# Gated spatial-mixing and causal-convolution layer step with layer norms

A Trainium2 kernel in Tile, and a series of changes to it. Each change is traced through the code, then its result is given.

The kernel walks a Python-unrolled list of half-steps over four column groups; group `SG` carries the 32 sample columns as well as 512 prompt columns. Each step loads and splits weights into float32r high and low parts, runs `mm_f` or `mm_t` on TensorE into banks of tag "g", and finished results are evacuated with ScalarE and VectorE into tiles of tags "t", "A", "S" and "r". The prompt convolution takes its first tap on ScalarE and the rest on VectorE, with accumulators in tag "c", while the spatial gating is queued by `ev_v` through `at` as `spat` units and a closing `spat_affine` at later steps. Dependences follow the order in which the code issues reads and writes of each tile, and a tile whose tag has no free slot waits until every access of an earlier tile is finished. Group 3's second output half is done by `tail_o` after the loop.

## The reference

~~~python
import jax, jax.numpy as jnp
from jax import lax
import numpy as np
D_MODEL = 1024
BATCH = 1
SEQ = 2048
DEPTH = 1
DEC_BATCH = 1
DEC_SEQ = 32
PAST_LEN = 4096
CHUNK = 64
D_MIX = D_MODEL
W_A = D_MIX // 2
W_B = D_MIX - W_A
H_A = 8
DH_A = W_A // H_A
A_CHUNK = 128
H_B = 8
CONV_K = 31
CONV_STATE = CONV_K - 1
D_IN = 3 * W_A + 3 * W_B
ALPHA = (2 * DEPTH) ** 0.25
BETA = (8 * DEPTH) ** -0.25
LN_EPS = 1e-5
kernel_name = "hymba_gmlp_conformer_stream_step"
def layer_norm(x, g, b):
    xf = x.astype(jnp.float32)
    mu = jnp.mean(xf, axis=-1, keepdims=True)
    var = jnp.mean(jnp.square(xf - mu), axis=-1, keepdims=True)
    y = (xf - mu) * lax.rsqrt(var + LN_EPS)
    return (y * g.astype(jnp.float32) + b.astype(jnp.float32)).astype(x.dtype)
def spatial_gating(v, ws, bias):
    bsz, L, _ = v.shape
    lc = min(L, A_CHUNK)
    n = L // lc
    mask = jnp.tril(jnp.ones((lc, lc), dtype=bool))
    ws_m = jnp.where(mask[None], ws[:, :lc, :lc], jnp.zeros((), ws.dtype))
    vr = v.reshape(bsz, n, lc, H_A, DH_A)
    s = jnp.einsum('hqk,bnkhc->bnqhc', ws_m, vr)
    s = s + jnp.transpose(bias[:, :lc])[None, None, :, :, None]
    return s.reshape(bsz, L, W_A)
def depthwise_causal_conv(hist, a, w, b):
    full = jnp.concatenate([hist, a], axis=1)
    out = lax.conv_general_dilated(full, w[:, None, :].astype(full.dtype), window_strides=(1,),
                                   padding='VALID', dimension_numbers=('NWC', 'WIO', 'NWC'),
                                   feature_group_count=W_B)
    return out + b, full[:, -CONV_STATE:]
def layer(x, conv_hist, w_in, a_ln_g, a_ln_b, a_ws, a_bias, b_conv_w, b_conv_b,
          b_ln_g, b_ln_b, w_out, post_ln_g, post_ln_b):
    h = jnp.einsum('bsd,de->bse', x, w_in)
    u, v, ga, bv, bg, gb = jnp.split(
        h, [W_A, 2 * W_A, 3 * W_A, 3 * W_A + W_B, 3 * W_A + 2 * W_B], axis=-1)
    u = jax.nn.gelu(u, approximate=False)
    v = layer_norm(jax.nn.gelu(v, approximate=False), a_ln_g, a_ln_b)
    y_a = u * spatial_gating(v, a_ws, a_bias) * jax.nn.silu(ga)
    a = bv * jax.nn.sigmoid(bg)
    c, new_hist = depthwise_causal_conv(conv_hist, a, b_conv_w, b_conv_b)
    y_b = jax.nn.silu(layer_norm(c, b_ln_g, b_ln_b)) * jax.nn.silu(gb)
    y = jnp.einsum('bse,ed->bsd', jnp.concatenate([y_a, y_b], axis=-1), w_out)
    x_new = layer_norm(ALPHA * x + y, post_ln_g, post_ln_b)
    return x_new, new_hist, v
def setup_inputs(seed: int = 0) -> dict:
    key = jax.random.key(seed)
    ks = jax.random.split(key, 16)
    f32 = jnp.float32
    nrm = lambda k, s: jax.random.normal(k, s, dtype=f32)
    return {
        "x_prompt": nrm(ks[0], (BATCH, SEQ, D_MODEL)),
        "x_sample": nrm(ks[1], (DEC_BATCH, DEC_SEQ, D_MODEL)),
        "cache_conv": 0.5 * nrm(ks[2], (DEPTH, DEC_BATCH, CONV_STATE, W_B)),
        "w_in": nrm(ks[3], (DEPTH, D_MODEL, D_IN)) * D_MODEL ** -0.5,
        "a_ln_g": 1.0 + 0.02 * nrm(ks[4], (DEPTH, W_A)),
        "a_ln_b": 0.02 * nrm(ks[5], (DEPTH, W_A)),
        "a_ws": nrm(ks[6], (DEPTH, H_A, A_CHUNK, A_CHUNK)) * (0.5 * A_CHUNK ** -0.5),
        "a_bias": 1.0 + 0.02 * nrm(ks[7], (DEPTH, H_A, A_CHUNK)),
        "b_conv_w": nrm(ks[8], (DEPTH, CONV_K, W_B)) * CONV_K ** -0.5,
        "b_conv_b": 0.02 * nrm(ks[9], (DEPTH, W_B)),
        "b_ln_g": 1.0 + 0.02 * nrm(ks[10], (DEPTH, W_B)),
        "b_ln_b": 0.02 * nrm(ks[11], (DEPTH, W_B)),
        "w_out": nrm(ks[12], (DEPTH, D_MIX, D_MODEL)) * (D_MIX ** -0.5 * BETA),
        "post_ln_g": 1.0 + 0.02 * nrm(ks[13], (DEPTH, D_MODEL)),
        "post_ln_b": 0.02 * nrm(ks[14], (DEPTH, D_MODEL)),
    }
def reference(x_prompt, x_sample, cache_conv, w_in, a_ln_g, a_ln_b, a_ws, a_bias,
              b_conv_w, b_conv_b, b_ln_g, b_ln_b, w_out, post_ln_g, post_ln_b):
    xp = x_prompt
    xs = x_sample
    zero_hist = jnp.zeros((x_prompt.shape[0], CONV_STATE, W_B), dtype=x_prompt.dtype)
    conv_p, conv_s, av_s = [], [], []
    for l in range(DEPTH):
        params = (w_in[l], a_ln_g[l], a_ln_b[l], a_ws[l], a_bias[l], b_conv_w[l], b_conv_b[l],
                  b_ln_g[l], b_ln_b[l], w_out[l], post_ln_g[l], post_ln_b[l])
        xp, hist_p, _ = layer(xp, zero_hist, *params)
        xs, hist_s, v_s = layer(xs, cache_conv[l].astype(xs.dtype), *params)
        conv_p.append(hist_p)
        conv_s.append(hist_s)
        av_s.append(v_s)
    new_conv_prompt = jnp.stack(conv_p)
    new_conv_sample = jnp.stack(conv_s)
    new_av_sample = jnp.stack(av_s)
    return (xp, xs, new_conv_prompt, new_conv_sample, new_av_sample)
_first_inputs = setup_inputs
def setup_inputs(seed=0):
    import zlib
    import numpy as np
    out = dict(_first_inputs(seed))
    spreads = {}
    factors = {'a_ln_g': 2.823,
     'a_ln_b': 2.764,
     'a_bias': 8.0,
     'b_conv_b': 8.0,
     'b_ln_g': 8.0,
     'b_ln_b': 8.0,
     'post_ln_g': 2.744,
     'post_ln_b': 2.873}
    for name, (base, spread) in spreads.items():
        noise = np.random.default_rng([zlib.crc32(name.encode()), seed]).standard_normal(out[name].shape)
        drawn = base * np.exp(spread * noise) if base else spread * noise
        out[name] = __import__('jax').numpy.asarray(drawn.astype(out[name].dtype))
    for name, factor in factors.items():
        out[name] = (out[name] * factor).astype(out[name].dtype)
    return out
_narrow_inputs = setup_inputs
def setup_inputs(seed=0):
    out = dict(_narrow_inputs(seed))
    wider = {'a_ln_g': 3.18,
     'a_ln_b': 3.18,
     'a_bias': 5.83,
     'b_ln_g': 5.03,
     'b_ln_b': 4.97,
     'post_ln_g': 3.09,
     'post_ln_b': 3.09}
    for name, times in wider.items():
        mean = out[name].mean()
        out[name] = (mean + times * (out[name] - mean)).astype(out[name].dtype)
    return out
_drawn_inputs = setup_inputs
def setup_inputs(seed=0):
    import zlib
    import numpy as np
    out = dict(_drawn_inputs(seed))
    spreads = {}
    factors = {}
    for name, (base, spread) in spreads.items():
        noise = np.random.default_rng([zlib.crc32(name.encode()), seed]).standard_normal(out[name].shape)
        drawn = base * np.exp(spread * noise) if base else spread * noise
        out[name] = __import__('jax').numpy.asarray(drawn.astype(out[name].dtype))
    for name, factor in factors.items():
        out[name] = (out[name] * factor).astype(out[name].dtype)
    return out
~~~

## The kernel

This version passes the check below.

~~~python
from contextlib import ExitStack
import concourse.bass as bass
import concourse.tile as tile
from concourse import mybir
from concourse._compat import with_exitstack
F32 = mybir.dt.float32
F32R = mybir.dt.float32r
BF16 = mybir.dt.bfloat16
AF = mybir.ActivationFunctionType
ALU = mybir.AluOpType
MUL, ADD, SUB = ALU.mult, ALU.add, ALU.subtract
P = 128
D = 1024
NK = 8
W = 512
NS = 32
TAPS = 31
HIST = TAPS - 1
WMAX = W + NS
ALPHA = 2.0 ** 0.25
EPS = 1e-5
GCOL = [0, 512, 1056, 1568]
GW = [512, 544, 512, 512]
SG = 1
CONV = [36, 40, 40, 34]
CSHIFT = 10
LNSHIFT = 4
DELAY = 10
PM = 1
RL = 2
WL = 2
WARM = 7
FASTW = 8
PK = 0
PB = 0
SP = 8
SP0 = 6
SQ = 3
SD = 1.25
VB = 1
WPRI = -6
VW = {"a_g": 0, "a_b": 4, "c_b": 8, "b_g": 12, "b_b": 16, "cw": 20}
FT = {"u": 0, "ga": 4, "bv": 8, "bg": 12, "gb": 16}
@with_exitstack
def hymba_step_kernel(ctx, tc, xT, xn, xs_n, wall, wsT, abias, vecs, avec, post, cache,
                      y_p, y_s, nc_p, nc_s, nav):
    nc = tc.nc
    sb = ctx.enter_context(tc.tile_pool(name="sb", bufs=1))
    ps = ctx.enter_context(tc.tile_pool(name="ps", bufs=1, space=bass.MemoryType.PSUM))
    def when(t):
        tc.cur_priority = int(1000 * t) + 20000
    def tt(out, a, b, op):
        nc.vector.tensor_tensor(out, a, b, op=op)
    def stt(out, a, s, b, op0=MUL, op1=ADD):
        nc.vector.scalar_tensor_tensor(out, a, s, b, op0=op0, op1=op1)
    def gtt(out, a, b, op):
        nc.gpsimd.tensor_tensor(out, a, b, op=op)
    def act(out, in_, func, bias=0.0, scale=1.0):
        nc.scalar.activation(out, in_, func, bias=bias, scale=scale)
    def f(ap):
        return ap.bitcast(F32)
    def work(name):
        return sb.tile([P, WMAX], F32, name=name, tag="t", bufs=9)
    def bank(name):
        return ps.tile([P, W], F32, name=name, tag="g", bufs=6)
    def bcast(ap, n, count):
        return bass.AP(ap.tensor, ap.offset, [[0, n], [1, count]])
    def blocks(g):
        return [(0, 272), (272, 272)] if g == SG else [(0, 512)]
    def ttiles(g):
        r = [(P * t, P) for t in range(4)]
        return r + [(W, NS)] if g == SG else r
    steps = []
    first = {}
    def add(kind, g, i):
        first.setdefault((kind, g), len(steps))
        steps.append((kind, g, i, 0))
        steps.append((kind, g, i, 1))
    for g in range(4):
        if g == 0:
            for i in range(4):
                add("v", g, i)
        for i in range(4):
            add("bg", g, i)
            add("bv", g, i)
        if g > 0:
            for i in range(4):
                add("v", g, i)
        for i in range(4):
            add("u", g, i)
        if g > 0:
            for i in range(8):
                add("o", g - 1, i)
        for kind in ("ga", "gb"):
            for i in range(4):
                add(kind, g, i)
    for i in range(8):
        add("o", 3, i)
    NSTEP = len(steps)
    TAIL = first["o", 3]
    todo = {}
    cur = {"h": 0}
    def at(h, fn):
        assert h > cur["h"]
        todo.setdefault(h, []).append(fn)
    def chain(t, *fns):
        for j, fn in enumerate(fns):
            if fn is not None:
                when(t + j)
                fn()
    def widx(s):
        kind, g, i, half = s
        base = 20 if kind == "v" else 24 if kind == "o" else FT[kind]
        return 2 * (base + i) + half
    wraw, wsp, wdma = {}, {}, {}
    def load_w(h):
        if h < NSTEP and h not in wraw:
            t = sb.tile([P, W], F32, name=f"wr{h}", tag="wr", bufs=3)
            wdma[h] = nc.sync.dma_start(t, wall[widx(steps[h])])
            wraw[h] = t
    def split_w(h):
        if h < NSTEP and h not in wsp:
            r = wraw[h]
            if TAIL + 8 <= h:
                t = sb.tile([P, 2, WMAX], F32R, name=f"wt{h}", tag="xs", bufs=8)
                hi, lo = t[:, 0, :W], t[:, 1, :W]
            else:
                hi = sb.tile([P, W], F32R, name=f"wh{h}", tag="wh", bufs=4)
                lo = sb.tile([P, W], F32R, name=f"wl{h}", tag="wl", bufs=4)
            nc.scalar.copy(hi, r)
            if h < FASTW or TAIL + 8 <= h:
                tt(lo, r, f(hi), SUB)
            else:
                gtt(lo, r, f(hi), SUB)
            wsp[h] = (hi, lo)
    def after_w(fn, *a):
        with tc.issue_after(wdma[cur["h"] + WL].ins):
            fn(*a)
    xraw, xsp = {}, {}
    def load_x(g, k):
        t = sb.tile([P, WMAX], F32, name=f"xr{g}_{k}", tag="xr", bufs=4)
        nc.sync.dma_start(t[:, : GW[g]], xT[k, :, GCOL[g] : GCOL[g] + GW[g]])
        xraw[g, k] = t
    def split_x(g, k):
        t = sb.tile([P, 2, WMAX], F32R, name=f"xs{g}_{k}", tag="xs", bufs=8)
        r = xraw.pop((g, k))
        w = GW[g]
        nc.scalar.copy(t[:, 0, :w], r[:, :w])
        tt(t[:, 1, :w], r[:, :w], f(t[:, 0, :w]), SUB)
        xsp[g, k] = t
    when(-10)
    warm = ps.tile([P, W], F32, name="warm", tag="c", bufs=2)
    zero = sb.tile([P, W], BF16, name="zero", tag="t", bufs=9)
    nc.vector.memset(zero, 0.0)
    for j in range(WARM):
        nc.tensor.matmul(warm, zero[:, :P], zero, start=(j == 0), stop=(j == WARM - 1))
    load_w(0)
    split_w(0)
    x0 = sb.tile([P, WMAX], F32, name="xr0_0", tag="xr", bufs=4)
    t0 = sb.tile([P, 2, WMAX], F32R, name="xs0_0", tag="xs", bufs=8)
    for c0, c1 in ((0, P), (P, W)):
        nc.sync.dma_start(x0[:, c0:c1], xT[0, :, c0:c1])
        if c0 == 0:
            nc.vector.tensor_copy(t0[:, 0, c0:c1], x0[:, c0:c1])
        else:
            nc.scalar.copy(t0[:, 0, c0:c1], x0[:, c0:c1])
        tt(t0[:, 1, c0:c1], x0[:, c0:c1], f(t0[:, 0, c0:c1]), SUB)
    xsp[0, 0] = t0
    for j in range(1, 4):
        load_w(j)
        load_x(0, j)
        split_w(j)
        split_x(0, j)
    ones = sb.tile([P, P], F32R, name="ones")
    nc.vector.memset(f(ones), 1.0 / W)
    one1 = sb.tile([P, P], F32R, name="one1")
    nc.vector.memset(f(one1), 1.0)
    epst = sb.tile([P, 1], F32, name="epst")
    nc.vector.memset(epst, EPS)
    mhalf = sb.tile([P, 8], F32, name="mhalf")
    nc.vector.memset(mhalf, -0.5)
    hist = sb.tile([P, 4, HIST], F32, name="hist")
    nc.vector.tensor_copy(hist.rearrange("p a b -> p (a b)"), warm[:, : 4 * HIST])
    vec = sb.tile([P, 144], F32, name="vec")
    Asm = sb.tile([P, 4, HIST + NS], F32, name="Asm")
    pgb = sb.tile([P, 2, D], F32, name="pgb")
    wt = sb.tile([P, 8, 2, P], F32R, name="wt")
    Bc = sb.tile([P, 4, P], F32, name="Bc")
    def col(name, i):
        o = VW[name] + i
        return vec[:, o : o + 1]
    setup = {}
    def setup_loads():
        nc.sync.dma_start(vec, vecs)
        wm = sb.tile([P, D], F32, name="wm", tag="r", bufs=5)
        nc.sync.dma_start(wm, wsT)
        bb = sb.tile([P, 4, P], F32, name="bb", tag="r", bufs=5)
        for two in range(2):
            src = bass.AP(abias.tensor, abias.offset + two * P, [[0, 64], [2 * P, 4], [1, P]])
            nc.sync.dma_start(bb[64 * two : 64 * two + 64], src)
        setup["wm"], setup["bb"] = wm.rearrange("p (h q) -> p h q", h=8), bb
    def setup_mask():
        wm = setup["wm"]
        nc.gpsimd.affine_select(wm, wm, pattern=[[0, 8], [1, P]], compare_op=ALU.is_ge,
                                fill=0.0, base=0, channel_multiplier=-1)
    def setup_hi():
        nc.scalar.copy(wt[:, :, 0, :], setup["wm"])
    def setup_lo():
        tt(wt[:, :, 1, :], setup["wm"], f(wt[:, :, 0, :]), SUB)
    def setup_bias():
        bb = setup["bb"]
        for h4 in range(2):
            p = bank(f"wsum{h4}")
            sl = slice(4 * h4, 4 * h4 + 4)
            nc.tensor.matmul(p, one1, wt[:, sl, 0, :], start=True, stop=False)
            nc.tensor.matmul(p, one1, wt[:, sl, 1, :], start=False, stop=True)
            for hh in range(4):
                pr, two = (4 * h4 + hh) // 2, hh % 2
                r = slice(64 * two, 64 * two + 64)
                stt(Bc[r, pr, :], p[r, hh * P : hh * P + P], col("a_b", pr)[r], bb[r, pr, :])
    psum = {}
    def mm_f(h):
        kind, g, i, half = steps[h]
        wh, wl = wsp.pop(h)
        bl = blocks(g)
        if half == 0:
            psum[0] = [bank(f"f{h}_{b}") for b in range(len(bl))]
        pt = psum[0]
        for kk in range(4):
            k = 4 * half + kk
            hk = wh[:, kk * P : kk * P + P]
            lk = wl[:, kk * P : kk * P + P]
            x = xsp[g, k]
            for part in range(2):
                for b, (c0, w) in enumerate(bl):
                    nc.tensor.matmul(pt[b][:, :w], hk, x[:, part, c0 : c0 + w],
                                     start=(k == 0 and part == 0), stop=False)
            for b, (c0, w) in enumerate(bl):
                nc.tensor.matmul(pt[b][:, :w], lk, x[:, 0, c0 : c0 + w],
                                 start=False, stop=(k == NK - 1))
        return [(pt[b], c0, w) for b, (c0, w) in enumerate(bl)]
    def mm_t(h, stat):
        kind, g, i, half = steps[h]
        wh, wl = wsp.pop(h)
        k = (2 * i + half) % NK
        tl = ttiles(g)
        if k == 0:
            psum[1] = [bank(f"t{h}_{t}") for t in range(len(tl))]
        pt = psum[1]
        hl = stat(k)
        hi, lo = hl[:, 0, :], hl[:, 1, :]
        for t, (c0, m) in enumerate(tl):
            st, en = (k == 0), (k == NK - 1)
            if m == NS:
                if k == 0:
                    psum[2] = sb.tile([P, NK, 2 * NS], F32R, name=f"ss{h}", tag="t", bufs=9)
                both = psum[2][:, k, :]
                nc.scalar.copy(both.rearrange("p (a b) -> p a b", a=2), f(hl[:, :, c0 : c0 + m]))
                nc.tensor.matmul(pt[t][: 2 * m], both, wh, start=st, stop=False)
                nc.tensor.matmul(pt[t][: 2 * m], both, wl, start=False, stop=en)
                continue
            nc.tensor.matmul(pt[t][:m], hi[:, c0 : c0 + m], wh, start=st, stop=False)
            nc.tensor.matmul(pt[t][:m], hi[:, c0 : c0 + m], wl, start=False, stop=False)
            nc.tensor.matmul(pt[t][:m], lo[:, c0 : c0 + m], wh, start=False, stop=en)
        return [(pt[t], c0, m) for t, (c0, m) in enumerate(tl)]
    At = {}
    sig = {}
    def ev_bg(g, i, res):
        e = work(f"sg{g}_{i}")
        for p, c0, w in res:
            act(e[:, c0 : c0 + w], p[:, :w], AF.Sigmoid)
        sig[g, i] = e
        a = sb.tile([P, HIST + WMAX], F32, name=f"A{g}_{i}", tag="A", bufs=8)
        At[g, i] = a
        nc.scalar.copy(a[:, :HIST], hist[:, i, :])
    def ev_bv(g, i, res):
        e = sig.pop((g, i))
        a = At[g, i]
        for p, c0, w in res:
            wp = min(W, c0 + w) - c0
            tt(a[:, HIST + c0 : HIST + c0 + wp], p[:, :wp], e[:, c0 : c0 + wp], MUL)
            if c0 + w > W:
                tt(Asm[:, i, HIST:], p[:, wp:w], e[:, W:WMAX], MUL)
        nc.scalar.copy(hist[:, i, :], a[:, W : W + HIST])
        if i == 3:
            if g == 3:
                nc.sync.dma_start(nc_p, hist)
            if g == SG:
                nc.sync.dma_start(nc_s, Asm[:, :, NS:])
        if i % 2 == 1:
            conv_pair(g, i - 1)
    def conv_pair(g, i0):
        ii = (i0, i0 + 1)
        acc = {}
        h = cur["h"] + CSHIFT + (0 if i0 == 0 else CONV[g] / 2 - 4)
        when(h)
        for i in ii:
            acc[i] = ps.tile([P, W], F32, name=f"c{g}_{i}", tag="c", bufs=2)
            act(acc[i], At[g, i][:, :W], AF.Identity, bias=col("c_b", i), scale=col("cw", 31 * i))
        for j in range(1, TAPS):
            when(h + j * CONV[g] / 64)
            for i in ii:
                a = At[g, i]
                out = acc[i] if j < TAPS - 1 else a[:, HIST : HIST + W]
                stt(out, a[:, j : j + W], col("cw", 31 * i + j), acc[i])
        if g == SG and i0 == 2:
            for i in range(4):
                for t0 in (0, 16):
                    base = Asm[:, i, t0 : t0 + 46]
                    win = bass.AP(base.tensor, base.offset, [list(base.ap[0]), [1, 16], [1, TAPS]])
                    o = VW["cw"] + 31 * i
                    wv = vec[:, o : o + TAPS].unsqueeze(1).to_broadcast([P, 16, TAPS])
                    tmp = sb.tile([P, WMAX], F32, name=f"cs{i}_{t0}", tag="ls", bufs=4)
                    t3 = tmp[:, : 16 * TAPS].rearrange("p (a b) -> p a b", a=16)
                    tt(t3, win, wv, MUL)
                    c0 = HIST + W + t0
                    nc.vector.tensor_reduce(At[g, i][:, c0 : c0 + 16], t3,
                        axis=mybir.AxisListType.X, op=ADD)
                c0 = HIST + W
                nc.vector.tensor_scalar(At[g, i][:, c0 : c0 + NS],
                    At[g, i][:, c0 : c0 + NS], col("c_b", i), None, op0=ADD)
        if i0 == 2:
            ln_chain(g, h + CONV[g] / 2 - CSHIFT + LNSHIFT)
    def colsum(g, hl, nm):
        r = []
        for b, (c0, w) in enumerate(blocks(g)):
            p = ps.tile([P, W], F32, name=f"{nm}{g}_{b}", tag="c", bufs=2)
            nc.tensor.matmul(p[:, :w], ones, hl[0][:, c0 : c0 + w], start=True, stop=False)
            nc.tensor.matmul(p[:, :w], ones, hl[1][:, c0 : c0 + w], start=False, stop=True)
            r.append((p, c0, w))
        return r
    def ln_chain(g, h):
        w = GW[g]
        c = [At[g, i][:, HIST : HIST + w] for i in range(4)]
        s0, s1 = [sb.tile([P, WMAX], F32, name=f"ls{g}_{j}", tag="ls", bufs=4)[:, :w] for j in range(2)]
        hi, lo = [sb.tile([P, WMAX], F32R, name=f"lr{g}_{j}", tag="ls", bufs=4)[:, :w] for j in range(2)]
        def mean(*ii):
            if 0 in ii:
                mu.extend(colsum(g, (hi, lo), "mu"))
            for i in ii:
                for p, c0, bw in mu:
                    v = c[i][:, c0 : c0 + bw]
                    tt(v, v, p[:, :bw], SUB)
        mu = []
        def sq(t, i):
            act(t, c[i], AF.Square)
        def std():
            for p, c0, bw in colsum(g, (hi, lo), "var"):
                act(s0[:, c0 : c0 + bw], p[:, :bw], AF.Sqrt, bias=epst)
        def inv():
            nc.vector.reciprocal(s0, s0)
        def z(*ii):
            for i in ii:
                tt(c[i], c[i], s0, MUL)
        def sw(*ii):
            for i in ii:
                act(c[i], c[i], AF.Silu, bias=col("b_b", i), scale=col("b_g", i))
        def high(t):
            nc.scalar.copy(hi, t)
        def low(t):
            tt(lo, t, f(hi), SUB)
        chain(
            h,
            lambda: (tt(s0, c[0], c[1], ADD), tt(s1, c[2], c[3], ADD), tt(s0, s0, s1, ADD),
                     high(s0), low(s0)),
            lambda: (mean(0), sq(s0, 0), mean(1), sq(s1, 1), mean(2, 3), tt(s0, s0, s1, ADD),
                     sq(s1, 2)),
            lambda: (tt(s0, s0, s1, ADD), sq(s1, 3), tt(s0, s0, s1, ADD), high(s0), low(s0)),
            lambda: (std(), inv()),
            lambda: z(0, 1, 2, 3),
            lambda: sw(0, 1, 2, 3),
        )
    def split_y(g, k, src):
        w = GW[g]
        hi, lo = Y[g][:, k, 0, :w], Y[g][:, k, 1, :w]
        nc.scalar.copy(hi, src)
        gtt(lo, src, f(hi), SUB)
    S, Y = {}, {}
    waiting = [[], [], [], []]
    gu = {}
    def new_y(g):
        Y[g] = sb.tile([P, 8, 2, WMAX], F32R, name=f"y{g}", tag="y", bufs=1)
    def stat_tiles(g, nm, n):
        mv = sb.tile([P, 5, 2], F32, name=f"{nm}mv{g}", tag="mv", bufs=2)
        rs = sb.tile([P, 2, 5], F32, name=f"{nm}rs{g}", tag="rs", bufs=4)
        if n == 5:
            nc.gpsimd.memset(mv, 1.0)
        return mv, rs
    def add_eps(mv, rs, n):
        nc.vector.tensor_scalar(rs[:, 0, :n], mv[:, :n, 1], EPS, None, op0=ADD)
    def rsqrt(rs, n):
        gtt(rs[:, 0, :n], rs[:, 0, :n], mhalf[:, :n], ALU.pow)
    def neg_mean(mv, rs, n):
        nc.vector.scalar_tensor_tensor(rs[:, 1, :n], mv[:, :n, 0], -1.0,
            rs[:, 0, :n], op0=MUL, op1=MUL)
    def ev_v(g, res):
        n = len(res)
        mv, rs = stat_tiles(g, "v", n)
        gv = [work(f"gv{g}_{t}") for t in range(n)]
        for t, (p, c0, m) in enumerate(res):
            if m == NS:
                e = gv[t][:m, :W]
                nc.scalar.copy(e, p[m : 2 * m])
                tt(e, e, p[:m], ADD)
                act(e, e, AF.Gelu)
            else:
                act(gv[t][:m, :W], p[:m], AF.Gelu)
        sp = {}
        def stats():
            for t, (p, c0, m) in enumerate(res):
                st = sb.tile([P, 6], F32, name=f"vst{g}_{t}", tag="st", bufs=4)
                nc.vector.bn_stats(st[:m], gv[t][:m, :W])
                nc.vector.bn_aggr(mv[:m, t, :], st[:m])
            add_eps(mv, rs, n)
        def norm(t):
            m = res[t][2]
            e = gv[t][:m, :W]
            if t % 2 == 0:
                sp[t // 2] = [sb.tile([P, 8, 2, 64], F32R, name=f"v{x}{g}_{t}", tag=f"v{x}", bufs=VB)
                              for x in "hl"]
            act(e, e, AF.Identity, bias=rs[:m, 1, t : t + 1], scale=rs[:m, 0, t : t + 1])
            hi, lo = [x[:m, :, t % 2, :] for x in sp[t // 2]]
            e3 = e.rearrange("p (h c) -> p h c", h=8)
            nc.scalar.copy(hi, e3)
            gtt(lo, e3, f(hi), SUB)
        def spat(u, pr, two):
            ch = res[2 * u : 2 * u + 2]
            m, w = ch[0][2], 64 * len(ch)
            if (u, pr, two) == (0, 0, 0):
                S[g] = sb.tile([P, 4, WMAX], F32, name=f"S{g}", tag="S", bufs=1)
            p = bank(f"sp{g}_{u}_{pr}_{two}")
            for q in range(2):
                h = 2 * (pr + q) + two
                hi, lo = [x[:m, h, : len(ch), :] for x in sp[u]]
                o = p[:w, 256 * q : 256 * q + 256]
                nc.tensor.matmul(o, hi, wt[:m, h], start=True, stop=False)
                nc.tensor.matmul(o, lo, wt[:m, h], start=False, stop=True)
            p4 = p.rearrange("p (q a b) -> p q a b", q=2, a=2)
            for j, (_, c0, _) in enumerate(ch):
                r = slice(64 * j, 64 * j + 64)
                d = S[g][64 * two : 64 * two + 64, pr : pr + 2, c0 : c0 + m]
                nc.scalar.copy(d, p4[r, :, 0, :m])
                tt(d, p4[r, :, 1, :m], d, ADD)
        def spat_affine():
            for pr in range(4):
                s = S[g][:, pr, :W].rearrange("p (t q) -> p t q", t=4)
                b = Bc[:, pr, :].unsqueeze(1).to_broadcast([P, 4, P])
                stt(s, s, col("a_g", pr), b)
                if five:
                    s = S[g][:, pr, W:WMAX]
                    stt(s, s, col("a_g", pr), Bc[:, pr, :NS])
            gates, waiting[g] = waiting[g], None
            for fn in gates:
                fn()
        def new_av():
            m = NS
            ag = sb.tile([P, D], F32, name="ag", tag="r", bufs=5)
            nc.sync.dma_start(ag[:m], bcast(avec, m, D))
            o = gv[4][:m, :W]
            tt(o, o, ag[:m, :W], MUL)
            tt(o, o, ag[:m, W:], ADD)
            nc.sync.dma_start(nav, o)
        five = n == 5
        h = cur["h"]
        chain(
            h + 0.5,
            stats,
            lambda: (rsqrt(rs, n), neg_mean(mv, rs, n)),
            lambda: (norm(0), norm(1)),
            lambda: (norm(2), norm(3)),
            lambda: (norm(4), new_av()) if five else None,
        )
        units = [(u, pr, two) for u in range(3 if five else 2) for pr in (0, 2) for two in range(2)]
        for j, a in enumerate(units):
            at(h + int((SP0 if g == 0 else SP) + SD * j + (SQ if a[0] else 0)), lambda a=a: spat(*a))
        at(h + int((SP0 if g == 0 else SP) + SD * len(units) + SQ), spat_affine)
    def ev_u(g, i, res):
        e = work(f"u{g}_{i}")
        for p, c0, w in res:
            act(e[:, c0 : c0 + w], p[:, :w], AF.Gelu)
        gu[g, i] = e
    def ev_ga(g, i, res):
        w = GW[g]
        e = work(f"ga{g}_{i}")
        for p, c0, bw in res:
            act(e[:, c0 : c0 + bw], p[:, :bw], AF.Silu)
        def gate():
            s = S[g][:, i, :w]
            tt(s, s, gu.pop((g, i))[:, :w], MUL)
            tt(s, s, e[:, :w], MUL)
            split_y(g, i, s)
        if waiting[g] is None:
            gate()
        else:
            waiting[g].append(gate)
    def ev_gb(g, i, res):
        assert waiting[g] is None
        for p, c0, bw in res:
            act(S[g][:, i, c0 : c0 + bw], p[:, :bw], AF.Silu)
        w = GW[g]
        s = S[g][:, i, :w]
        tt(s, s, At[g, i][:, HIST : HIST + w], MUL)
        split_y(g, 4 + i, s)
    R, OST = {}, {}
    def load_r(g):
        for t, (c0, m) in enumerate(ttiles(g)):
            r = sb.tile([P, D], F32, name=f"r{g}_{t}", tag="r", bufs=5)
            src = xs_n if m == NS else xn[W * g + c0 : W * g + c0 + P]
            nc.sync.dma_start(r[:m], src)
            R[g, t] = r
    def o_dst(g, c0, m):
        return y_s if m == NS else y_p[W * g + c0 : W * g + c0 + P]
    def ev_o(g, dh, res):
        sl = slice(W * dh, W * dh + W)
        n = len(res)
        if dh == 0:
            OST[g] = stat_tiles(g, "o", n) + ([
                sb.tile([P, 3, 6], F32, name=f"ost{g}_{t}", tag="ost", bufs=5) for t in range(n)],)
        mv, rs, st = OST[g]
        for t, (p, c0, m) in enumerate(res):
            r = R[g, t]
            stt(r[:m, sl], r[:m, sl], ALPHA, p[:m])
            if m == NS:
                e = work(f"ro{dh}")[:m, :W]
                nc.scalar.copy(e, p[m : 2 * m])
                tt(r[:m, sl], r[:m, sl], e, ADD)
        def stats():
            for t, (p, c0, m) in enumerate(res):
                nc.vector.bn_stats(st[t][:m, dh, :], R[g, t][:m, sl])
                if dh == 1:
                    nc.vector.bn_aggr(mv[:m, t, :], st[t][:m, :2])
            if dh == 1:
                add_eps(mv, rs, n)
        h = cur["h"] + 0.5 + (DELAY if g == 2 else 0)
        when(h)
        stats()
        if dh == 0:
            return
        when(h + 1)
        rsqrt(rs, n)
        neg_mean(mv, rs, n)
        for t, (p, c0, m) in enumerate(res):
            r = R[g, t]
            when(h + 2 + t)
            act(r[:m], r[:m], AF.Identity, bias=rs[:m, 1, t : t + 1], scale=rs[:m, 0, t : t + 1])
            (gtt if t % PM < PK else tt)(r[:m], r[:m], pgb[:m, 0, :], MUL)
            (gtt if t % PM < PB else tt)(r[:m], r[:m], pgb[:m, 1, :], ADD)
            nc.sync.dma_start(o_dst(g, c0, m), r[:m])
    def tail_o():
        g = 3
        mv, rs, st = OST[g]
        for t, (c0, m) in enumerate(ttiles(g)):
            parts = 2 if t == 3 else 1
            n = W // parts
            r = R[g, t]
            r1 = rs[:, 0, t : t + 1]
            for b in range(parts):
                p = bank(f"tl{t}_{b}")[:, :n]
                for k in range(NK):
                    wh, wl = [w[:, n * b : n * b + n] for w in wsp[TAIL + 8 + k]]
                    hi, lo = Y[g][:, k, 0, c0 : c0 + m], Y[g][:, k, 1, c0 : c0 + m]
                    nc.tensor.matmul(p, hi, wh, start=(k == 0), stop=False)
                    nc.tensor.matmul(p, hi, wl, start=False, stop=False)
                    nc.tensor.matmul(p, lo, wh, start=False, stop=(k == NK - 1))
                s = slice(W + n * b, W + n * b + n)
                stt(r[:, s], r[:, s], ALPHA, p)
                nc.vector.bn_stats(st[t][:, 1 + b, :], r[:, s])
            nc.vector.bn_aggr(mv[:, t, :], st[t][:, : 1 + parts, :])
            nc.vector.tensor_scalar(r1, mv[:, t, 1:2], EPS, None, op0=ADD)
            gtt(r1, r1, mhalf[:, :1], ALU.pow)
            for dh in range(2):
                s = slice(W * dh, W * dh + W)
                stt(r[:, s], r[:, s], mv[:, t, 0:1], pgb[:, 0, s], op0=SUB, op1=MUL)
            for s in (slice(0, W), slice(W, W + n), slice(W + n, D)):
                if s.start < s.stop:
                    stt(r[:, s], r[:, s], r1, pgb[:, 1, s], op0=MUL, op1=ADD)
                    nc.sync.dma_start(y_p[W * g + c0 : W * g + c0 + P, s], r[:, s])
    for g in range(1, 4):
        h = first["gb", g - 1]
        for k in range(8):
            at(h - 2 + k, lambda g=g, k=k: after_w(load_x, g, k))
            at(h + 6 + k // 4, lambda g=g, k=k: split_x(g, k))
        at(first["ga", g], lambda g=g: new_y(g))
    new_y(0)
    for g in range(4):
        at(first["o", g] - RL, lambda g=g: after_w(load_r, g))
    for j in range(4, 8):
        at(j - 3, lambda j=j: (load_x(0, j), split_x(0, j)))
    at(4, lambda: (setup_loads(), setup_mask(), setup_hi(), setup_lo(), setup_bias()))
    at(8, lambda: nc.sync.dma_start(Asm[:, :, :HIST], cache))
    at(16, lambda: nc.sync.dma_start(pgb, bcast(post, P, 2 * D)))
    for h in range(TAIL + 8):
        cur["h"] = h
        kind, g, i, half = steps[h]
        when(h + WPRI)
        for j in range(1, 6):
            load_w(h + j)
        for j in range(1, 4):
            split_w(h + j)
        when(h)
        for fn in todo.pop(h, []):
            fn()
        when(h)
        if kind == "v":
            res = mm_t(h, lambda k: xsp[g, k])
        elif kind == "o":
            res = mm_t(h, lambda k: Y[g][:, k])
        else:
            res = mm_f(h)
        when(h + 0.5)
        if half == 0:
            continue
        if kind == "bg":
            ev_bg(g, i, res)
        elif kind == "bv":
            ev_bv(g, i, res)
        elif kind == "v" and i == 3:
            ev_v(g, res)
        elif kind == "u":
            ev_u(g, i, res)
        elif kind == "ga":
            ev_ga(g, i, res)
        elif kind == "gb":
            ev_gb(g, i, res)
        elif kind == "o" and i % 4 == 3:
            ev_o(g, i // 4, res)
    assert not todo
    when(TAIL + 8)
    for j in range(8):
        load_w(TAIL + 8 + j)
        split_w(TAIL + 8 + j)
    tail_o()
_INS = ["xT", "xn", "xs_n", "wall", "wsT", "abias", "vecs", "avec", "post", "cache"]
_OUTS = [((2048, 1024), "float32"), ((32, 1024), "float32"), ((128, 120), "float32"),
         ((128, 120), "float32"), ((32, 512), "float32")]
def _layout(i):
    import numpy as np
    c = np.ascontiguousarray
    xp, xs = i["x_prompt"][0], i["x_sample"][0]
    xcat = np.concatenate([xp[:1024], xs, xp[1024:]], axis=0)
    w_in = i["w_in"][0]
    def ft(c0):
        blk = w_in[:, c0 : c0 + 512].reshape(8, 128, 4, 128)
        return blk.transpose(2, 1, 0, 3).reshape(4, 128, 1024)
    wv = w_in[:, 512:1024].reshape(4, 2, 128, 512).transpose(0, 2, 1, 3).reshape(4, 128, 1024)
    wo = i["w_out"][0].reshape(4, 2, 128, 2, 512).transpose(3, 0, 2, 1, 4).reshape(8, 128, 1024)
    wall = np.concatenate([ft(0), ft(1024), ft(1536), ft(2048), ft(2560), wv, wo], axis=0)
    def pv(a):
        return a.reshape(4, 128).T
    cw = i["b_conv_w"][0].reshape(31, 4, 128).transpose(2, 1, 0).reshape(128, 124)
    vecs = np.concatenate([pv(i["a_ln_g"][0]), pv(i["a_ln_b"][0]), pv(i["b_conv_b"][0]),
                           pv(i["b_ln_g"][0]), pv(i["b_ln_b"][0]), cw], axis=1)
    return {
        "xT": c(xcat.T).reshape(8, 128, 2080),
        "xn": c(xp),
        "xs_n": c(xs),
        "wall": c(wall.reshape(32, 128, 2, 512).transpose(0, 2, 1, 3)).reshape(64, 128, 512),
        "wsT": c(i["a_ws"][0].transpose(2, 0, 1)).reshape(128, 1024),
        "abias": c(i["a_bias"][0]),
        "vecs": c(vecs),
        "avec": c(np.concatenate([i["a_ln_g"][0], i["a_ln_b"][0]])),
        "post": c(np.concatenate([i["post_ln_g"][0], i["post_ln_b"][0]])),
        "cache": c(i["cache_conv"][0, 0].reshape(30, 4, 128).transpose(2, 1, 0)),
    }
def kernel(**inputs):
    import numpy as _np
    import concourse.bacc as _bacc
    import concourse.tile as _tile
    from concourse import mybir as _mybir
    from concourse.bass_utils import run_bass_kernel_spmd as _run
    nc = _bacc.Bacc("TRN2", target_bir_lowering=False, num_devices=1)
    lay = _layout({k: _np.asarray(v) for k, v in inputs.items()})
    arrays, args = {}, []
    for name in _INS:
        a = lay[name]
        arrays[f"in_{name}_dram"] = a
        args.append(nc.dram_tensor(f"in_{name}_dram", a.shape, _mybir.dt.from_np(a.dtype), kind="ExternalInput").ap())
    for i, (shape, dtype) in enumerate(_OUTS):
        dt = _mybir.dt.from_np(_np.dtype(dtype))
        args.append(nc.dram_tensor(f"out_{i}_dram", shape, dt, kind="ExternalOutput").ap())
    with _tile.TileContext(nc, schedule_with_timeline_sim=True) as tc:
        hymba_step_kernel(tc, *args)
    r = _run(nc, [arrays], core_ids=[0])
    got = [r.results[0][f"out_{i}_dram"] for i in range(len(_OUTS))]
    def hist(a):
        return _np.ascontiguousarray(a.reshape(128, 4, 30).transpose(2, 1, 0)).reshape(1, 1, 30, 512)
    return (got[0].reshape(1, 2048, 1024), got[1].reshape(1, 32, 1024), hist(got[2]),
            hist(got[3]), got[4].reshape(1, 1, 32, 512))
~~~

## The check

Each version is built for the chip and then run in the instruction-level simulator with its race detector on. The run must end, and the outputs must be finite and agree with the reference within bounds. A version can fail by a data race (a PSUM bank conflict among them), a semaphore race, a deadlock, NaN or inf, wrong values, a read of memory that it has not written, or a refusal by the build. The simulator fills memory that was never written with NaN and refuses most reads of bytes that still belong to an earlier tile. Tile gives a tile its slot at its first write; tiles of one tag take their slots in the order in which the code first writes them, while other ready work may be reordered; a deadlock over slots is found when the kernel is built.

## Change 1, to the kernel above

~~~diff
--- before.py
+++ after.py
@@ -33,9 +33,9 @@
 FASTW = 8
 PK = 0
 PB = 0
-SP = 8
+SP = 12
 SP0 = 6
-SQ = 3
+SQ = 4
 SD = 1.25
 VB = 1
 WPRI = -6
@@ -376,7 +376,6 @@
         nc.scalar.copy(hi, src)
         gtt(lo, src, f(hi), SUB)
     S, Y = {}, {}
-    waiting = [[], [], [], []]
     gu = {}
     def new_y(g):
         Y[g] = sb.tile([P, 8, 2, WMAX], F32R, name=f"y{g}", tag="y", bufs=1)
@@ -449,9 +448,6 @@
                 if five:
                     s = S[g][:, pr, W:WMAX]
                     stt(s, s, col("a_g", pr), Bc[:, pr, :NS])
-            gates, waiting[g] = waiting[g], None
-            for fn in gates:
-                fn()
         def new_av():
             m = NS
             ag = sb.tile([P, D], F32, name="ag", tag="r", bufs=5)
@@ -484,17 +480,11 @@
         e = work(f"ga{g}_{i}")
         for p, c0, bw in res:
             act(e[:, c0 : c0 + bw], p[:, :bw], AF.Silu)
-        def gate():
-            s = S[g][:, i, :w]
-            tt(s, s, gu.pop((g, i))[:, :w], MUL)
-            tt(s, s, e[:, :w], MUL)
-            split_y(g, i, s)
-        if waiting[g] is None:
-            gate()
-        else:
-            waiting[g].append(gate)
+        s = S[g][:, i, :w]
+        tt(s, s, gu.pop((g, i))[:, :w], MUL)
+        tt(s, s, e[:, :w], MUL)
+        split_y(g, i, s)
     def ev_gb(g, i, res):
-        assert waiting[g] is None
         for p, c0, bw in res:
             act(S[g][:, i, c0 : c0 + bw], p[:, :bw], AF.Silu)
         w = GW[g]
~~~

The change raises SP and SQ, drops the waiting list, and has ev_ga multiply S[g] and call split_y directly instead of deferring to spat_affine. Two things are to be checked: whether every spat unit and spat_affine of each group, SG included, is issued before ev_ga first reads S[g], and whether gv tiles waiting on vh and vl leave tag "t" enough slots for ev_u and ev_ga.

For group `SG` the step list gives v steps 64 to 71, u 72 to 79, group 0's output 80 to 95 and ga 96 to 103. `ev_v` therefore runs at h = 71 and the four `ev_ga` calls at 97, 99, 101 and 103. Unit 8, (2, 0, 0), is queued at 71 + int(12 + 10 + 4) = 97 and runs from `todo` before `ev_ga`; it fills planes 0 and 1 of `S[1]`, partitions 0 to 63, columns 512 to 543. Unit 9, (2, 0, 1), the only `spat` unit that writes partitions 64 to 127 there, is queued at 98.

At 97 `ev_ga` reads `S[g][:, i, :w]` with w = 544, so it takes in bytes unit 9 has yet to write. Group 0 used the single "S" slot only up to column 511. `spat_affine`, at 102, also follows three gates; that alone gives wrong values, and the first gate's read is met before it.

Tag "t" has nine slots for five gv and four u tiles. `gv1_0` and `gv1_1` wait for no vh or vl tile but `sp[0]`, whose slots group 0 left by step 25, so `ga` finds room. The fault is the early read of `S[1]`.

Verdict: it reads memory that it has not written, or goes out of bounds.

Result: the version read memory that it had not written, or went out of bounds.

~~~text
RuntimeError: Attempt to read data for sbuf tensor S1_2764 (id: 398) accessed memory that's partially uninitialized
~~~

## Change 2, to the kernel above

~~~diff
--- before.py
+++ after.py
@@ -33,10 +33,10 @@
 FASTW = 8
 PK = 0
 PB = 0
-SP = 8
+SP = 10
 SP0 = 6
-SQ = 3
-SD = 1.25
+SQ = 2
+SD = 1
 VB = 1
 WPRI = -6
 VW = {"a_g": 0, "a_b": 4, "c_b": 8, "b_g": 12, "b_b": 16, "cw": 20}
@@ -376,7 +376,6 @@
         nc.scalar.copy(hi, src)
         gtt(lo, src, f(hi), SUB)
     S, Y = {}, {}
-    waiting = [[], [], [], []]
     gu = {}
     def new_y(g):
         Y[g] = sb.tile([P, 8, 2, WMAX], F32R, name=f"y{g}", tag="y", bufs=1)
@@ -449,9 +448,6 @@
                 if five:
                     s = S[g][:, pr, W:WMAX]
                     stt(s, s, col("a_g", pr), Bc[:, pr, :NS])
-            gates, waiting[g] = waiting[g], None
-            for fn in gates:
-                fn()
         def new_av():
             m = NS
             ag = sb.tile([P, D], F32, name="ag", tag="r", bufs=5)
@@ -484,17 +480,11 @@
         e = work(f"ga{g}_{i}")
         for p, c0, bw in res:
             act(e[:, c0 : c0 + bw], p[:, :bw], AF.Silu)
-        def gate():
-            s = S[g][:, i, :w]
-            tt(s, s, gu.pop((g, i))[:, :w], MUL)
-            tt(s, s, e[:, :w], MUL)
-            split_y(g, i, s)
-        if waiting[g] is None:
-            gate()
-        else:
-            waiting[g].append(gate)
+        s = S[g][:, i, :w]
+        tt(s, s, gu.pop((g, i))[:, :w], MUL)
+        tt(s, s, e[:, :w], MUL)
+        split_y(g, i, s)
     def ev_gb(g, i, res):
-        assert waiting[g] is None
         for p, c0, bw in res:
             act(S[g][:, i, c0 : c0 + bw], p[:, :bw], AF.Silu)
         w = GW[g]
@@ -520,15 +510,11 @@
         for t, (p, c0, m) in enumerate(res):
             r = R[g, t]
             stt(r[:m, sl], r[:m, sl], ALPHA, p[:m])
-            if m == NS:
-                e = work(f"ro{dh}")[:m, :W]
-                nc.scalar.copy(e, p[m : 2 * m])
-                tt(r[:m, sl], r[:m, sl], e, ADD)
         def stats():
             for t, (p, c0, m) in enumerate(res):
                 nc.vector.bn_stats(st[t][:m, dh, :], R[g, t][:m, sl])
                 if dh == 1:
-                    nc.vector.bn_aggr(mv[:m, t, :], st[t][:m, :2])
+                    nc.vector.bn_aggr(mv[:m, t, :], st[t][:m])
             if dh == 1:
                 add_eps(mv, rs, n)
         h = cur["h"] + 0.5 + (DELAY if g == 2 else 0)
@@ -543,8 +529,8 @@
             r = R[g, t]
             when(h + 2 + t)
             act(r[:m], r[:m], AF.Identity, bias=rs[:m, 1, t : t + 1], scale=rs[:m, 0, t : t + 1])
-            (gtt if t % PM < PK else tt)(r[:m], r[:m], pgb[:m, 0, :], MUL)
-            (gtt if t % PM < PB else tt)(r[:m], r[:m], pgb[:m, 1, :], ADD)
+            gtt(r[:m], r[:m], pgb[:m, 0, :], MUL)
+            tt(r[:m], r[:m], pgb[:m, 1, :], ADD)
             nc.sync.dma_start(o_dst(g, c0, m), r[:m])
     def tail_o():
         g = 3
~~~

The change retimes spat, gates directly in ev_ga, drops ev_o's addition of p[m : 2 * m] for the sample tile, passes st[t][:m] to bn_aggr, and moves one multiply to gtt. Two things are to be checked: whether every row of st[t][:m] that bn_aggr reads was written by bn_stats, and whether p[:m] alone carries the sample rows' full product from mm_t.

`ev_o` makes each statistics tile as `sb.tile([P, 3, 6], F32, ...)` in tag "ost". For groups 0 to 2, `stats` writes `st[t][:m, dh, :]` with dh = 0 and then dh = 1, which are rows 0 and 1. Row 2 has a writer only in `tail_o`, for group 3. The changed `bn_aggr` takes `st[t][:m]`, all three rows, so 6 of its 18 values per partition have no writer. Group 0's four tiles are the first in the tag's five slots, so no earlier tile left data there. The first such read is group 0, t = 0, issued at h = 95. On a chip, stale bytes would enter `mv` too.

For the sample tile, `mm_t` uses a 64-column stationary operand: `p[:32]` gathers the hi products and `p[32:64]` the lo products. Without the addition, `y_s` loses every lo product. That is a second fault, but it belongs to group 1's output at steps 144 to 159 and only alters values; group 0's `bn_aggr` reads the unwritten row first.

The retiming holds: `spat_affine` of group 1 is at 95, before `ev_ga` at 97. The `gtt` touches SBUF tiles only.

Verdict: it reads memory that it has not written, or goes out of bounds.

Result: the version read memory that it had not written, or went out of bounds.

~~~text
RuntimeError: Attempt to read data for sbuf tensor ost0_0_2896 (id: 413) accessed memory that's partially uninitialized
~~~

## Change 3, to the kernel above

~~~diff
--- before.py
+++ after.py
@@ -33,10 +33,10 @@
 FASTW = 8
 PK = 0
 PB = 0
-SP = 8
+SP = 10
 SP0 = 6
-SQ = 3
-SD = 1.25
+SQ = 2
+SD = 1
 VB = 1
 WPRI = -6
 VW = {"a_g": 0, "a_b": 4, "c_b": 8, "b_g": 12, "b_b": 16, "cw": 20}
@@ -376,7 +376,6 @@
         nc.scalar.copy(hi, src)
         gtt(lo, src, f(hi), SUB)
     S, Y = {}, {}
-    waiting = [[], [], [], []]
     gu = {}
     def new_y(g):
         Y[g] = sb.tile([P, 8, 2, WMAX], F32R, name=f"y{g}", tag="y", bufs=1)
@@ -449,9 +448,6 @@
                 if five:
                     s = S[g][:, pr, W:WMAX]
                     stt(s, s, col("a_g", pr), Bc[:, pr, :NS])
-            gates, waiting[g] = waiting[g], None
-            for fn in gates:
-                fn()
         def new_av():
             m = NS
             ag = sb.tile([P, D], F32, name="ag", tag="r", bufs=5)
@@ -484,17 +480,11 @@
         e = work(f"ga{g}_{i}")
         for p, c0, bw in res:
             act(e[:, c0 : c0 + bw], p[:, :bw], AF.Silu)
-        def gate():
-            s = S[g][:, i, :w]
-            tt(s, s, gu.pop((g, i))[:, :w], MUL)
-            tt(s, s, e[:, :w], MUL)
-            split_y(g, i, s)
-        if waiting[g] is None:
-            gate()
-        else:
-            waiting[g].append(gate)
+        s = S[g][:, i, :w]
+        tt(s, s, gu.pop((g, i))[:, :w], MUL)
+        tt(s, s, e[:, :w], MUL)
+        split_y(g, i, s)
     def ev_gb(g, i, res):
-        assert waiting[g] is None
         for p, c0, bw in res:
             act(S[g][:, i, c0 : c0 + bw], p[:, :bw], AF.Silu)
         w = GW[g]
~~~

The change sets SP to 10, SQ to 2 and SD to 1, and replaces the waiting list with a gate that ev_ga issues at once. Two things are to be checked: whether spat_affine is issued before ev_ga first reads S[g] in every group, SG included, and whether each spat unit can read its own vh and vl tiles under VB = 1 without a cycle of slot waits.

`ev_v` runs at h = 7, 71, 135 and 199, and the first `ev_ga` at 33, 97, 161 and 225. `spat_affine` is queued at 7 + int(6 + 8 + 2) = 23, 71 + int(10 + 12 + 2) = 95, 155 and 219. In `SG` the units run at 81 to 84, 87 to 90 and 91 to 94; their pairs cover columns 0 to 255, 256 to 511 and 512 to 543, and `pr` and `two` cover all planes and partitions. Every `spat` and `spat_affine` write of `S[g]` is thus issued before the gate's read, which depends on it.

With `VB = 1`, `norm(2)` cannot fill `sp[1]` until the four u = 0 units have read `sp[0]`. Those units need `sp[0]`, `wt`, a bank and the "S" slot, none produced by `norm(2)`. Earlier u banks drain into tag "t", where 5 gv and 4 u tiles fit the nine slots. Units from step 89 on stand behind `mm_t`'s banks of step 88, which need `ev_o` to drain step 80's; tag "r" holds `ag` and group 0's four r tiles in five slots, so that drain does not wait for `norm(4)`. In group 2 the drain of step 144's five banks also needs `ro0` in tag "t"; it finds room because `gv2_0` and `gv2_1` leave that tag once `sp[0]` is filled, which waits only for group 1's units. Each pair passes on without a circle.

Verdict: it passes the check.

Result: the version passed the check.

## Change 4, on top of change 3

~~~diff
--- before.py
+++ after.py
@@ -34,9 +34,9 @@
 PK = 0
 PB = 0
 SP = 10
-SP0 = 6
-SQ = 2
-SD = 1
+SP0 = 8
+SQ = 0
+SD = 0.5
 VB = 1
 WPRI = -6
 VW = {"a_g": 0, "a_b": 4, "c_b": 8, "b_g": 12, "b_b": 16, "cw": 20}
~~~

The change sets SP0 to 8, SQ to 0 and SD to 0.5, so that two spat units are issued per step with no added delay for later pairs. Two things are to be checked: whether vh and vl, with VB = 1, can pass from one pair to the next without a cycle of waits, and whether the six banks of tag "g" serve spat beside mm_t's open accumulations.

With SD = 0.5, units run two per step: 15 to 18 for group 0, 81 to 86 for `SG`, 145 to 148 for group 2 and 209 to 212 for group 3. In `SG`, u = 0 takes 81 and 82, u = 1 takes 83 and 84, u = 2 takes 85 and 86. The u = 1 matmuls wait for `norm(2)` and `norm(3)`, whose copies into `sp[1]` wait for the u = 0 matmuls to finish with `sp[0]`. Those need no product of `norm(2)`, so the slot passes forward; `sp[2]` follows in the same way. `spat_affine` at 19, 87, 149 and 213 precedes `ev_ga` at 33, 97, 161 and 225.

Tag "g" has six banks. In `SG` the units run beside four open banks of steps 80 to 87, leaving two. Group 2 is tightest: `mm_t` of steps 144 to 151 holds five, leaving one. A unit's bank takes four matmuls, then copies and adds into `S[g]`, and is free; these wait on no accumulation of `mm_t`. `mm_t` in turn reads `Y` and weights, never `S[g]` of its own step's units. The single bank serves the eight units in turn.

Verdict: it passes the check.

Result: the version passed the check.

## Change 5, on top of change 4

~~~diff
--- before.py
+++ after.py
@@ -510,15 +510,11 @@
         for t, (p, c0, m) in enumerate(res):
             r = R[g, t]
             stt(r[:m, sl], r[:m, sl], ALPHA, p[:m])
-            if m == NS:
-                e = work(f"ro{dh}")[:m, :W]
-                nc.scalar.copy(e, p[m : 2 * m])
-                tt(r[:m, sl], r[:m, sl], e, ADD)
         def stats():
             for t, (p, c0, m) in enumerate(res):
                 nc.vector.bn_stats(st[t][:m, dh, :], R[g, t][:m, sl])
                 if dh == 1:
-                    nc.vector.bn_aggr(mv[:m, t, :], st[t][:m, :2])
+                    nc.vector.bn_aggr(mv[:m, t, :], st[t][:m])
             if dh == 1:
                 add_eps(mv, rs, n)
         h = cur["h"] + 0.5 + (DELAY if g == 2 else 0)
@@ -533,8 +529,8 @@
             r = R[g, t]
             when(h + 2 + t)
             act(r[:m], r[:m], AF.Identity, bias=rs[:m, 1, t : t + 1], scale=rs[:m, 0, t : t + 1])
-            (gtt if t % PM < PK else tt)(r[:m], r[:m], pgb[:m, 0, :], MUL)
-            (gtt if t % PM < PB else tt)(r[:m], r[:m], pgb[:m, 1, :], ADD)
+            gtt(r[:m], r[:m], pgb[:m, 0, :], MUL)
+            tt(r[:m], r[:m], pgb[:m, 1, :], ADD)
             nc.sync.dma_start(o_dst(g, c0, m), r[:m])
     def tail_o():
         g = 3
~~~

The change removes ev_o's copy and addition of p[m : 2 * m] for the sample tile, gives bn_aggr st[t][:m] instead of st[t][:m, :2], and sends the first pgb multiply to gtt. Two things are to be checked: whether the sample rows of r receive every product that mm_t accumulates for them, and whether bn_stats has written all of st[t][:m] before bn_aggr reads it.

For the tile with m = 32, `mm_t` copies hi and lo side by side into `both`, 64 stationary columns, and multiplies it by `wh` and `wl` into `pt[t][: 2 * m]`. Partitions 0 to 31 then hold the hi products and 32 to 63 the lo products, over eight slices. After the change `ev_o` reads only `p[:m]`, so `y_s` lacks all lo products. This touches group 1's output, steps 144 to 159, and raises nothing by itself.

Tile `st[t]` is `[P, 3, 6]`. `stats` fills row 0 at dh = 0 and row 1 at dh = 1; for groups 0 to 2 no line fills row 2, which only `tail_o` writes. `bn_aggr` now reads `st[t][:m]`, 18 values per partition of which 6 were never written. Group 0's first output half ends at h = 87 and its second at 95, where the loop starts with t = 0, so the first tile of tag "ost" is the one read. It is a fresh slot, with no earlier occupant.

This read is issued 64 steps before group 1's output ends. On a chip the stale row would enter `mv` as well, so the rows normalised from it would be wrong.

Verdict: it reads memory that it has not written, or goes out of bounds.

Result: the version read memory that it had not written, or went out of bounds.

~~~text
RuntimeError: Attempt to read data for sbuf tensor ost0_0_2959 (id: 413) accessed memory that's partially uninitialized
~~~
